# A change to a kernel

A Trainium2 kernel in raw Bass. Each change is traced through the code before it is run; then its result is given, and at the end why.

## The inputs

From the reference program:

~~~python
D_MODEL = 1024
BATCH = 1
SEQ = 256
DEPTH = 1
HEAD_DIM = 64
NSA_HEADS = 8
NSA_GROUPS = 2
NSA_REP = NSA_HEADS // NSA_GROUPS
CMP_BLOCK = 32
CMP_STRIDE = 16
CMP_HIDDEN = 256
SEL_BLOCK = 64
SEL_TOPK = 16
NSA_WINDOW = 512
NSA_QBLOCK = 128
SWA_HEADS = 8
SWA_KV_HEADS = 2
SWA_REP = SWA_HEADS // SWA_KV_HEADS
SWA_WINDOW = 128
SWA_QBLOCK = 128
D_FF = 4 * D_MODEL
NUM_BUCKETS = 32
MAX_DISTANCE = 1024
N_BIAS_HEADS = NSA_HEADS + SWA_HEADS
RMS_EPS = 1e-6
NSA_Q_DIM = NSA_HEADS * HEAD_DIM
NSA_KV_DIM = NSA_GROUPS * HEAD_DIM
SWA_Q_DIM = SWA_HEADS * HEAD_DIM
SWA_KV_DIM = SWA_KV_HEADS * HEAD_DIM
IN_SIZES = (NSA_Q_DIM,) + (NSA_KV_DIM,) * 6 + (3 * NSA_HEADS, SWA_Q_DIM, SWA_KV_DIM, SWA_KV_DIM, D_MODEL, D_MODEL)
IN_DIM = int(sum(IN_SIZES))
IN_OFFSETS = tuple(int(o) for o in np.cumsum(IN_SIZES)[:-1])
EPS = 1e-6
POOL_WINDOWS = (2, 4, 8, 16)
POOL_GROUPS = 4
POOL_WIDTH = D_MODEL // 2
POOL_GROUP_DIM = POOL_WIDTH // POOL_GROUPS
DN_HEADS = 8
CONV_WIDTH = 4
def setup_inputs(seed=0):
    out = dict(first_inputs(seed))
    for name, value in second_inputs(seed + 1).items():
        if name != "x":
            out[name + "_2"] = value
    return out
def setup_inputs(seed=0):
    import zlib
    import numpy as np
    out = dict(_drawn_inputs(seed))
    spreads = {}
    factors = {'attn_sinks': 6.288, 'dn_norm_w_2': 4.043, 'ffn_norm_w_2': 2.957}
    for name, (base, spread) in spreads.items():
        noise = np.random.default_rng([zlib.crc32(name.encode()), seed]).standard_normal(out[name].shape)
        drawn = base * np.exp(spread * noise) if base else spread * noise
        out[name] = jnp.asarray(drawn.astype(out[name].dtype))
    for name, factor in factors.items():
        out[name] = (out[name] * factor).astype(out[name].dtype)
    return out
~~~

## The kernel

This version passes the check below. Parts that the changes do not touch are left out, as marked.

~~~python
import concourse.bass as bass
from concourse import mybir
from contextlib import ExitStack
T = 256
D = 1024
EPS = 1e-6
UNITS = 465
KSL, KWN, QN0, KC, VC, TM, KSW, GA5, GB = 0, 1, 2, 6, 7, 8, 12, 30, 33
UPA, UPB, WO, MLP = 41, 45, 49, 57
XA, PGA, CK, CQVZ, PGA2, PU, PGB, DU, MX = 121, 125, 130, 138, 162, 165, 169, 177, 185
QU, DN, UP = 193, 209, 337
W1_AT = {15 + 2 * n: ("kv"[n // 4], n % 4) for n in range(8)}
# ... lines 13 to 21 left out
while _u < UP + 125:
    SLOTS.append((_u, _u + 1) if _u in PAIRS else (_u,))
    _u = SLOTS[-1][-1] + 1
SLOTS.append((UP + 125, UP + 126, UP + 127))
SLOT_OF = {u: s for s, units in enumerate(SLOTS) for u in units}
MLP_UNITS = [x for q in range(9) for x in (
    [("in", 4 * q + i) for i in range(4)] if q < 8 else []) + ([("out", q - 1, i) for i in range(4)] if q > 0 else [])]
HID = {x[1]: MLP + n for n, x in enumerate(MLP_UNITS) if x[0] == "in"}
OUT = {x[1:]: MLP + n for n, x in enumerate(MLP_UNITS) if x[0] == "out"}
CHAN = {CK + n: u for n, u in enumerate(
    [8 + h for h in range(8)] + [u for h in range(8) for u in (h, 16 + h, 24 + h)])}
# ... lines 33 to 38 stand in the diff
    if UPA + 6 <= u < UPA + 10:
        return 256
    if u == XA + 2:
# ... lines 42 to 46 left out
    if QU + 2 <= u < DN + 2:
        return 320
    return 384 if DN + 2 <= u < DN + 50 else 0
def bank_of(u):
# ... lines 51 to 75 left out
    def __init__(self, handle, steps, by=1):
        self.handle, self.by = handle, by
        self.order = list(steps)
        self.value = {s: by * (n + 1) for n, s in enumerate(self.order)}
        assert len(self.value) == len(self.order)
        self.told = 0
    def sent(self, step):
        assert self.order[self.told] == step, (step, self.order[self.told])
        self.told += 1
        return self.handle, self.by
    def at(self, step):
        return self.handle, self.value[step]
# ... lines 88 to 91 left out
    def until(self, unit, tick=0):
        while self.t < 4 * SLOT_OF[unit] + tick:
            yield
# ... lines 95 to 99 left out
def flat(x):
    return x.rearrange("p a b -> p (a b)")
# ... lines 102 to 105 left out
def half(tile):
    return slice(128 * tile, 128 * tile + 128)
def program(nc, I, out):
# ... lines 109 to 114 left out
    with ExitStack() as ctx:
        sb = lambda name, shape, dt: ctx.enter_context(nc.sbuf_tensor(name, shape, dt))
        steps = lambda name, order, by=1: Steps(ctx.enter_context(nc.semaphore(name)), order, by)
        big = sb("big", [128, 32768], F32)
        XW = sb("xw", [128, 8, 2 * T], F32R)
        GW = sb("gw", [128, 8, 2 * T], F32R)
        XH, XL, GH, GL = XW[:, :, 0:T], XW[:, :, T:2 * T], GW[:, :, 0:T], GW[:, :, T:2 * T]
        RR, RW = 4, 3
        raw = sb("raw", [128, RR, 1024], F32)
        WH = sb("wh", [128, RW, 1024], F32R)
        WL = sb("wl", [128, RW, 1024], F32R)
# ... lines 126 to 128 left out
        ET = misc[:, 0:512].rearrange("p (n t) -> p n t", n=2)
        GATE = misc[:, 512:768]
        IOTA = misc[:, 768:896]
        RS2 = misc[:, 896:900]
# ... lines 133 to 138 stand in the diff
        n = 0
        for name, w in (("mix_pre", 8), ("mix_post", 8), ("mlp_pre", 8), ("mlp_post", 8), ("mix2", 8), ("ffn", 8),
# ... lines 141 to 158 left out
        TMP = A.take(1024, T)
# ... lines 160 to 193 left out
        S = [A.take(512, T) for i in range(6)]
# ... lines 195 to 201 left out
        HRS = Z[:, 328:330]
# ... lines 203 to 205 left out
        HT = [TMP[:, i, :] for i in range(3)]
# ... lines 207 to 250 left out
        U1, U2K, UPOS, UJ = (SMALL[:, 256 * (7 + i):256 * (8 + i)].bitcast(U32).rearrange("p (t h k) -> p t h k", t=2,
                                                                                         k=16) for i in range(4))
# ... lines 253 to 259 stand in the diff
        halves = [(0, 0), (0, 1), (1, 0), (1, 1)]
        load = [steps(f"load{i}", range(i, UNITS, RR), 16) for i in range(RR)]
        early = [steps(f"early{i}", [i], 16) for i in range(2)]
        hi = steps("hi", halves + list(range(2, UNITS)))
        lo = steps("lo", halves + list(range(2, UNITS)))
        lop = steps("lo_pool", [u for u in range(UNITS) if lo_share(u)])
        unit = steps("unit", range(UP + 125))
# ... lines 267 to 278 stand in the diff
        for u in range(UP):
            if TM <= u < KSW or u in W1_AT or (MLP <= u < XA and MLP_UNITS[u - MLP][0] == "out"):
                continue
            bank_before[u] = _last.get(bank_of(u))
            _last[bank_of(u)] = u
# ... lines 284 to 351 left out
        rqD = steps("relu_sq", range(32))
# ... lines 353 to 434 left out
        tkD = steps("topk", [x for h in range(8) for x in [(h, tile, y) for tile in range(2) for y in TOP] + [
            (h, "uj"), (h, "upos")] + ([(h - 1, "red", k) for k in range(2)] if h else []) + [(h, "eq", k) for k in range(2)]]
            + ["max", "sub", (7, "red", 0), (7, "red", 1), "sum", "recip", "gate"])
        tkG = steps("topk_pool", [(h, x) for h in range(8) for x in ("pos", "f1", "j", "f2", "mul0", "mul1")])
        tkP = steps("topk_pe", ["ids", "gate"])
# ... lines 440 to 447 stand in the diff
        dnG = steps("down_pool", range(BUILD - DN, 128))
        puA = steps("part_hi", range(128))
        puD = steps("part_lo", range(128))
        oP = steps("out_pe", [(tile, k) for tile in range(2) for k in range(2)])
        fnA = steps("final_act", [(tile, x) for tile in range(2) for x in ("sq0", "sq1", "scale")])
        fnD = steps("final_dve", [(tile, x) for tile in range(2) for x in ("a", "g", "b", "scale")])
# ... lines 454 to 478 left out
        def due(first):
            return min(first + (2 if first == MLP + 63 else 3), UNITS)
        with nc.Block() as block:
# ... lines 482 to 575 left out
                        e.wait_ge(*(fnD if k else fnA).at((tile, "scale")))
# ... lines 577 to 580 left out
            def _(e):
                clock = Clock()
                def mm(o, a, b, first=True, last=True):
                    return e.matmul(o, a, b, start=first, stop=last, skip_group_check=True)
# ... lines 585 to 588 left out
                def lo_ready(u):
                    e.wait_ge(*lo.at(u))
                    if lo_share(u):
                        e.wait_ge(*lop.at(u))
# ... lines 593 to 607 left out
                def low_ready(u, k):
# ... lines 609 to 620 left out
                    elif MLP <= u < XA and MLP_UNITS[u - MLP][0] == "out" and MLP_UNITS[u - MLP][2] == 0:
                        e.wait_ge(*hD.at(4 * MLP_UNITS[u - MLP][1] + k))
                def bank_ready(u):
                    if bank_before.get(u) is not None:
                        e.wait_ge(*evacuated(bank_before[u]))
                    if u == QS_AT[0]:
                        e.wait_ge(*tmA.at((1, "gate")))
                    if u == OUT[0, 3]:
                        e.wait_ge(*stA.at(2))
                    if u == QU + 3:
                        e.wait_ge(*ogD.at(3))
                    if u == DN + 6:
                        e.wait_ge(*scA.at(6))
                def products(u, o, xh, xl, k0=0, first=True, last=True):
                    wh, wl = WH[:, u % RW, :], WL[:, u % RW, :]
                    nk = 8 if o.shape[-1] == T else 4
                    n = 0
                    for g in range(8 // nk):
                        t = o[:, T * g:T * g + T]
                        for k in range(nk):
                            c = half(k * 8 // nk + g)
                            if n == 0:
                                if first:
                                    bank_ready(u)
                                e.wait_ge(*hi.at(u))
                            if g == 0:
                                high_ready(u, k)
                            mm(t, wh[:, c], xh[:, k0 + k, :], first and n == 0, False)
                            if g == 0:
                                low_ready(u, k)
                            mm(t, wh[:, c], xl[:, k0 + k, :], False, False)
                            if n == 0:
                                lo_ready(u)
                            z = mm(t, wl[:, c], xh[:, k0 + k, :], False, last and k == nk - 1)
                            n += 1
                            if n == 8:
# ... lines 657 to 662 stand in the diff
                        for u in units:
                            o = banks[bank_of(u)][:, 0:T]
                            wh, wl = WH[:, u % RW, c], WL[:, u % RW, c]
                            if k == 0:
                                bank_ready(u)
                            if u < 2 and k % 4 == 0:
                                e.wait_ge(*hi.at((u, k // 4)))
                            elif k == 0:
                                e.wait_ge(*hi.at(u))
                            high_ready(u, k)
                            mm(o, wh, xh[:, k, :], k == 0, False)
# ... lines 674 to 680 left out
                            if k == 7:
                                z.then_inc(*unit.sent(u))
                        if k % 2:
                            yield
                def compress(u):
# ... lines 686 to 692 left out
                    e.wait_ge(*hi.at(u))
# ... lines 694 to 724 left out
                def expert_up(u):
# ... lines 726 to 729 left out
                    for tile in range(2):
# ... lines 731 to 742 left out
                        if tile == 1:
                            z.then_inc(*unit.sent(u))
                        yield
                        yield
                def last_expert_up():
                    for tile, k, n in [(0, 0, 125), (0, 1, 125), (0, 0, 126), (0, 1, 126), (0, 0, 127), (0, 1, 127)] + [
# ... lines 749 to 752 left out
                        if tile == 0 and k == 0:
                            e.wait_ge(*hi.at(u))
# ... lines 755 to 763 left out
                def stage(units):
# ... lines 765 to 770 left out
                        return products_and_compress(units)
                    if TM <= u < KSW:
# ... lines 773 to 778 stand in the diff
                    if PU <= u < PGB:
                        return products(u, b[:, :], XH, XL)
                    if MLP <= u < XA and MLP_UNITS[u - MLP][0] == "out":
                        q = MLP_UNITS[u - MLP][1]
                        return products(u, b[:, :], GH, GL, 4 * (q % 2), q == 0, q == 7)
                    if CK <= u < DU or MX <= u < QU or DN <= u:
# ... lines 785 to 882 left out
                def values(s):
                    tile, kind, c, g, heads, n, run = geometry(s)
                    nb = tile + 1
                    v = 128 * kind + 64 * g
                    if c == 0:
                        e.wait_ge(*(afD.at((run - 1, "scale")) if run else biD.at(0)))
                    if s == 0:
                        e.wait_ge(*tmA.at((1, "gate")))
                    e.wait_ge(*atC.at(s))
                    for m, h in enumerate(heads):
                        for j in range(nb):
                            z = columns(banks[6][:, 64 * h:64 * h + 64], PTS[s % 4][:, half(m * nb + j)],
                                        V[:, j, v:v + 64], j == 0, j == nb - 1)
                    z.then_inc(*atV.sent(s))
# ... lines 897 to 1041 left out
                def delta_side():
                    for x in QUADS:
                        yield from clock.until(CK + AT[x] // 4, AT[x] % 4)
                        four(x)
# ... lines 1046 to 1067 left out
                def topk_side():
                    b = banks[7]
                    yield from clock.until(QU + 61, 0)
                    e.wait_ge(*tkD.at((7, "red", 1)))
                    e.wait_ge(*scA.at(7))
                    for tile in range(2):
                        for n, src in enumerate((FP, FJ)):
                            z = e.transpose(b[:, 256 * n + 128 * tile:256 * n + 128 * tile + 128],
                                            src[:, tile, :, :].rearrange("p h k -> p (h k)"), ident[:, :])
                    z.then_inc(*tkP.sent("ids"))
                    yield from clock.until(QU + 61, 3)
                    e.wait_ge(*tkD.at("gate"))
                    e.wait_ge(*tkA.at("ids"))
                    for tile in range(2):
                        z = e.transpose(b[:, half(tile)], TS[:, tile, :, :].rearrange("p h k -> p (h k)"), ident[:, :])
                    z.then_inc(*tkP.sent("gate"))
                def build_side():
                    for g in range(NB):
                        yield from clock.until(BUILD + g, 0)
                        b = banks[(2, 7)[g % 2]]
# ... lines 1088 to 1097 stand in the diff
                    u = units[0]
                    if u in (MLP, XA):
                        turn(1 if u == MLP else 3)
# ... lines 1101 to 1112 left out
            def _(e):
                clock = Clock()
                at = {"split": 0, "evac": 0, "after": 0}
                def act(o, x, f, **kw):
                    return e.activation(o, x, f, **kw)
                def split(end):
                    while at["split"] < end:
                        u = at["split"]
                        at["split"] += 1
                        if u < 2:
                            for k in range(2):
                                w = slice(512 * k, 512 * k + 512)
                                e.wait_ge(*(load[u] if k else early[u]).at(u))
                                act(WH[:, u, w], raw[:, u, w], AF.Copy).then_inc(*hi.sent((u, k)))
                        else:
                            e.wait_ge(*load[u % RR].at(u))
                            if u >= RW:
                                e.wait_ge(*unit.at(u - RW))
                            act(WH[:, u % RW, :], raw[:, u % RR, :], AF.Copy).then_inc(*hi.sent(u))
                def unscaled(n, c, gain):
                    act(XH[:, c, :], H[:, c, :], AF.Copy, scale=gain[:, c:c + 1]).then_inc(*xhi.sent((n, c)))
# ... lines 1134 to 1137 left out
                def spread(n):
                    e.wait_ge(*stP.at((n, "spread")))
                    act(RSB, banks[BANK_STAT[n]][:, T:2 * T], AF.Copy).then_inc(*stA.sent(n))
# ... lines 1141 to 1148 left out
                def evac(u):
                    b = banks[bank_of(u)]
                    ps = b[:, 0:T]
                    if u == KSW - 1:
                        e.wait_ge(*unit.at(u))
                        e.wait_ge(*hrD.at(0))
                        for tile in range(2):
                            b = banks[(2, 0)[tile]]
                            act(V[:, tile, :], b[:, 0:384], AF.Copy,
                                scale=RS2[:, 2 + tile:3 + tile]).then_inc(*tmA.sent((tile, "v")))
                            act(GT[:, tile, :], b[:, 384:408], AF.Tanh,
                                scale=HRS[:, tile:tile + 1]).then_inc(*tmA.sent((tile, "gate")))
                    elif WO <= u < MLP:
                        c = u - WO
                        e.wait_ge(*unit.at(u))
                        square(1, c, ps)
                        act(Y[:, c, :], ps, AF.Copy).then_inc(*evA.sent(u))
                    elif MLP <= u < XA and MLP_UNITS[u - MLP][0] == "in":
                        n = MLP_UNITS[u - MLP][1]
# ... lines 1168 to 1174 stand in the diff
                        for k in range(2):
                            square(3, 2 * i + k, b[:, T * k:T * k + T])
                    elif u in CHAN and CHAN[u] < 24:
                        x = CHAN[u]
                        n = CONV_AT[x]
                        e.wait_ge(*unit.at(u))
                        if n >= 3:
                            e.wait_ge(*siA.at(CONV[n - 3]))
                        act(CT[n % 3], ps, AF.Copy, scale=COL["conv"][:, 4 * x + 3:4 * x + 4]).then_inc(*cvA.sent(x))
                    elif u in CHAN:
                        e.wait_ge(*unit.at(u))
                        act(SZ[:, CHAN[u] - 24, :], ps, AF.Silu).then_inc(*evA.sent(u))
                    elif PGA2 <= u < PU:
                        e.wait_ge(*unit.at(u))
                        act(GA2[:, 5 + u - PGA2, :], ps, AF.Tanh, scale=0.5).then_inc(*evA.sent(u))
                    elif PGB <= u < DU:
                        e.wait_ge(*unit.at(u))
                        act(GB2[:, u - PGB, :], ps, AF.Tanh, scale=0.5).then_inc(*evA.sent(u))
# ... lines 1193 to 1199 stand in the diff
                            e.wait_ge(*evD.at(QU + 15))
                        if m < T:
                            z = act(ACTS[:, n, m:T], ps[:, m:T], AF.Gelu)
                        if m > 0:
                            if n > BUILD - DN:
# ... lines 1205 to 1210 stand in the diff
                        e.wait_ge(*evD.at(u))
                        act(x, x, AF.Tanh, scale=0.5).then_inc(*thA.sent(u))
                    elif UPB <= u < WO:
# ... lines 1214 to 1216 left out
                        act(XH[:, k, :], SA[:, k, :], AF.Copy, scale=0.5).then_inc(*yA.sent(i))
                    elif MLP <= u < XA and MLP_UNITS[u - MLP][0] == "in":
                        n = MLP_UNITS[u - MLP][1]
                        e.wait_ge(*rqD.at(n))
                        if n >= 8:
                            e.wait_ge(*unit.at(OUT[n // 4 - 2, 3]))
                        act(GH[:, n % 8, :], HT[n % 3], AF.Copy).then_inc(*hA.sent(n))
                    elif PGA <= u < CK:
                        c = u - PGA
                        e.wait_ge(*evD.at(u))
                        act(GA2[:, c, :], GA2[:, c, :], AF.Tanh, scale=0.5).then_inc(*t2A.sent(c))
# ... lines 1228 to 1237 left out
                    elif DU <= u < MX:
                        c = u - DU
                        e.wait_ge(*mgD.at(c))
                        act(GH[:, c, :], GB2[:, c, :], AF.Copy, scale=0.5).then_inc(*mgA.sent(c))
# ... lines 1242 to 1353 left out
                def scaled_side(n):
                    for c in range(8):
                        if n == 4:
                            while clock.t < PACE[c + 1]:
                                yield
                        else:
                            yield from clock.until(QU + 3 + (c + 1) // 4, (c + 1) % 4)
                        if n == 4 and c == 3:
                            e.wait_ge(*baP.at("ba"))
                        e.wait_ge(*gsM.at((n, c)))
                        act(GH[:, c, :], TMP[:, c % 2, :], AF.Copy).then_inc(*ghi.sent((n, c)))
                def pool_side():
                    for g in range(4):
                        n = AT["pool", g] + 1
                        yield from clock.until(CK + n // 4, n % 4)
                        e.wait_ge(*qdP.at(("pool", g)))
                        act(XH[:, g, :], side_bank["pool", g][:, 0:T], AF.Copy,
                            scale=COL["pool_scale"][:, g:g + 1]).then_inc(*plA.sent(g))
                def copy_four(x):
# ... lines 1373 to 1390 left out
                    else:
                        act(VN[:, 8 * i + 1:8 * i + 8:2, :], b, AF.Copy).then_inc(*reA.sent(x))
# ... lines 1393 to 1404 left out
                def delta_side():
                    for n in range(-12, 190):
                        yield from clock.until(CK + n // 4, n % 4)
                        for x in QUADS:
                            if AT[x] == n - 1 and x[0] in ("y", "v0", "s", "o0", "v1"):
                                copy_four(x)
                        for i in range(2):
                            if n == REC[i] + 9:
                                squares(i, 0)
                            if n == REC[i] + 20:
                                squares(i, 1)
                        for i in range(4):
                            if n == ORD[i // 2] + 5 + 4 * (i % 2):
                                k = slice(2 * i, 2 * i + 2)
                                e.wait_ge(*ogD.at(i))
                                act(XH[:, k, :], tokens(VB[:, 4 * i:4 * i + 4, :]), AF.Copy).then_inc(*ogA.sent(i))
                def topk_side():
                    yield from clock.until(QU + 58, 0)
                    e.wait_ge(*tkD.at("sub"))
                    act(TS, TS, AF.Exp).then_inc(*tkA.sent("exp"))
                    yield from clock.until(QU + 61, 3)
                    e.wait_ge(*tkP.at("ids"))
                    act(ET, banks[7][:, :].rearrange("p (n t) -> p n t", n=2), AF.Copy).then_inc(*tkA.sent("ids"))
# ... lines 1428 to 1450 stand in the diff
                    if n == 0:
                        e.wait_ge(*foD.at(NB - 1))
                        e.wait_ge(*fiA.at(NB - 1))
                    if n >= BUILD - DN:
                        e.wait_ge(*dnG.at(n))
                    if n >= 8:
                        e.wait_ge(*unit.at(UP + n - 8))
                    act(XH[:, s, :], ACTS[:, n, :], AF.Copy).then_inc(*puA.sent(n))
                def up_side():
                    for n in range(128):
                        yield from clock.until(DN + 125 + n, 3)
                        up_high(n)
                e.wait_ge(*one.at("ones"))
                act(misc[:, 0:1], ones[:, 0:1], AF.Copy)
                e.wait_ge(*s_cols.at(0))
                for c in range(8):
# ... lines 1467 to 1469 left out
                    if c == 1:
                        split(1)
                    if c == 3:
                        split(2)
                split(3)
# ... lines 1475 to 1481 stand in the diff
                    if u == MX:
                        split(due(u))
                    if u in FEATURES_AT:
                        features(FEATURES_AT[u])
                    if u == XA - 2:
                        e.wait_ge(*unit.at(OUT[6, 3]))
                        e.wait_ge(*s_l2.at("inv"))
                        act(BAWH, BAW, AF.Copy).then_inc(*bwA.sent(0))
                    if u > QU + 4 and u % 2 == 0 and u < QU + 21:
# ... lines 1491 to 1496 stand in the diff
                        turn(1 if u == MLP else 3)
                    split(due(u))
# ... lines 1499 to 1503 left out
                for tile in range(2):
# ... lines 1505 to 1512 left out
                    act(O[:, tile, 0:512], O[:, tile, 0:512], AF.Copy, scale=fs[:, 3:4]).then_inc(*fnA.sent((tile, "scale")))
            @block.vector
            def _(e):
                clock = Clock()
                at = {"split": 0, "evac": 0, "after": 0}
                def tt(o, a, b, f):
                    return e.tensor_tensor(o, a, b, f)
                def stt(o, a, s, b, f, g):
                    return e.scalar_tensor_tensor(o, a, s, b, f, g)
                def split(end):
                    while at["split"] < end:
                        u = at["split"]
                        at["split"] += 1
                        if u < 2:
                            for k in range(2):
                                w = slice(512 * k, 512 * k + 512)
                                e.wait_ge(*hi.at((u, k)))
                                tt(WL[:, u, w], raw[:, u, w], WH[:, u, w].bitcast(F32), ALU.subtract).then_inc(*lo.sent((u, k)))
                        else:
                            w = slice(0, 1024 - lo_share(u))
                            e.wait_ge(*hi.at(u))
                            tt(WL[:, u % RW, w], raw[:, u % RR, w], WH[:, u % RW, w].bitcast(F32),
                               ALU.subtract).then_inc(*lo.sent(u))
# ... lines 1536 to 1574 left out
                def evac(u):
                    b = banks[bank_of(u)]
                    ps = b[:, 0:T]
                    if u in (KC, VC):
# ... lines 1579 to 1581 left out
                        tt(dst[64:128, 1, 0:256], ps[64:128, :], RSB[64:128, :], ALU.mult).then_inc(*evD.sent(u))
                    elif u in W1_AT:
                        return
                    elif u < TM or KSW <= u < UPA:
# ... lines 1586 to 1594 left out
                        e.wait_ge(*unit.at(u))
# ... lines 1596 to 1599 left out
                        tt(dst, ps, RSB, ALU.mult).then_inc(*evD.sent(u))
                    elif u == KSW - 1:
                        e.wait_ge(*tmA.at((1, "gate")))
                        e.tensor_scalar(GS, GT, 1.0, 0.5, ALU.add, ALU.mult).then_inc(*gtD.sent(0))
                    elif UPA <= u < UPB:
                        i = u - UPA
                        g = flat(SA[:, 2 * i:2 * i + 2, :])
                        e.wait_ge(*unit.at(u))
                        e.wait_ge(*thA.at(GA_AT[2 * i + 1]))
                        stt(g, g, 1.0, b[:, :], ALU.add, ALU.mult).then_inc(*evD.sent(u))
                    elif UPB <= u < WO:
                        i = u - UPB
                        g, s = flat(SB[:, 2 * i:2 * i + 2, :]), flat(SA[:, 2 * i:2 * i + 2, :])
                        e.wait_ge(*unit.at(u))
                        e.wait_ge(*thA.at(GB + 2 * i + 1))
                        if i > 1:
                            e.wait_ge(*upD.at(i - 2))
# ... lines 1617 to 1622 stand in the diff
                        tt(HT[n % 3], HT[n % 3], HT[n % 3], ALU.mult).then_inc(*rqD.sent(n))
                    elif MLP <= u < XA and MLP_UNITS[u - MLP][1] == 7:
                        i = MLP_UNITS[u - MLP][2]
# ... lines 1626 to 1630 left out
                    elif XA <= u < CK:
                        dst = XAT[:, u - XA, :] if u < PGA else GA2[:, u - PGA, :]
                        e.wait_ge(*unit.at(u))
                        if u == XA:
                            e.wait_ge(*stA.at(4))
                        tt(dst, ps, RSB, ALU.mult).then_inc(*evD.sent(u))
# ... lines 1637 to 1646 left out
                    elif PU <= u < PGB:
                        i = u - PU
                        g = flat(GA2[:, 2 * i:2 * i + 2, :])
                        e.wait_ge(*unit.at(u))
                        if i == 0:
                            e.wait_ge(*t2A.at(4))
                            e.wait_ge(*evA.at(PU - 1))
                        stt(g, g, 1.0, b[:, :], ALU.add, ALU.mult).then_inc(*evD.sent(u))
# ... lines 1655 to 1776 left out
                           ST[:, tile, 3, :, None].broadcast_to([128, 8, 64]), ALU.mult).then_inc(*csD.sent(("scale", tile)))
                        e.wait_ge(*csD.at(("scale", tile)))
                        e.wait_ge(*afD.at((2 * tile + 1, "add")))
# ... lines 1780 to 1812 left out
                        tt(r, r, GS[:, tile, 8 + 8 * kind:16 + 8 * kind], ALU.mult).then_inc(*afD.sent((run, "gate")))
# ... lines 1814 to 1818 left out
                        tt(OB[:, tile, :, :], o, sc, ALU.mult).then_inc(*afD.sent((run, "scale")))
                    elif kind == 0:
                        tt(OA[:, tile, :, :], o, sc, ALU.mult).then_inc(*afD.sent((run, "scale")))
# ... lines 1822 to 1824 left out
                        tt(OA[:, tile, :, :], OA[:, tile, :, :], TMPO, ALU.add).then_inc(*afD.sent((run, "add")))
# ... lines 1826 to 1854 left out
                def scaled_side(n):
                    gain = COL["mix2" if n == 4 else "ffn"]
                    for c in range(9):
                        if n == 4:
                            while clock.t < PACE[c]:
                                yield
                        else:
                            yield from clock.until(QU + 3 + c // 4, c % 4)
                        if c < 8:
                            e.wait_ge(*stA.at(n))
                            if c > 1:
                                e.wait_ge(*glo.at((n, c - 2)))
                            stt(TMP[:, c % 2, :], H[:, c, :], gain[:, c:c + 1], RSB, ALU.mult,
                                ALU.mult).then_inc(*gsM.sent((n, c)))
                        if c:
                            e.wait_ge(*ghi.at((n, c - 1)))
                            tt(GL[:, c - 1, :], TMP[:, (c - 1) % 2, :], GH[:, c - 1, :].bitcast(F32),
                               ALU.subtract).then_inc(*glo.sent((n, c - 1)))
# ... lines 1873 to 2012 left out
                def delta_side():
# ... lines 2014 to 2066 left out
                def topk_side():
# ... lines 2068 to 2071 left out
                    for h in range(8):
# ... lines 2073 to 2094 left out
                        for n, (pos, room) in enumerate(((FP, SC[:, 4 * h:4 * h + 4, :]), (FJ, QP[:, 2 * h:2 * h + 2, :]))):
                            e.wait_ge(*tkG.at((h, "f1" if n == 0 else "f2")))
                            tt(flat(room).rearrange("p (t k i) -> p t k i", t=2, i=16),
                               pos[:, :, h, :, None].broadcast_to([128, 2, 16, 16]),
                               I16[:, None, None, :].broadcast_to([128, 2, 16, 16]),
                               ALU.is_equal).then_inc(*tkD.sent((h, "eq", n)))
# ... lines 2101 to 2106 left out
                    e.wait_ge(*tkA.at("exp"))
# ... lines 2108 to 2111 left out
                    tt(TS, TS, R8[:, :, :, None].broadcast_to([128, 2, 8, 16]), ALU.mult).then_inc(*tkD.sent("gate"))
                def build_fold_side():
                    for g in range(NB):
                        yield from clock.until(BUILD + g, 1)
# ... lines 2116 to 2122 stand in the diff
                        tt(x, x, banks[(2, 7)[g % 2]][:, :].rearrange("p (t e) -> p e t", e=128)[:, 0:n, :],
# ... lines 2124 to 2138 stand in the diff
                        s = (n + 4) % 8
                        e.wait_ge(*puA.at(n))
                        tt(XL[:, s, :], ACTS[:, n, :], XH[:, s, :].bitcast(F32), ALU.subtract).then_inc(*puD.sent(n))
# ... lines 2142 to 2144 left out
                for c in range(8):
                    unscaled(0, c, COL["mix_pre"])
                    if c == 1:
                        split(1)
                    if c == 3:
# ... lines 2150 to 2156 stand in the diff
                    if u == MX:
                        split(due(u))
# ... lines 2159 to 2176 left out
                for tile in range(2):
# ... lines 2178 to 2188 left out
                    stt(O[:, tile, 512:1024], banks[4 + 2 * tile][:, :], fs[:, 3:4], FW[:, 512:1024], ALU.mult,
                        ALU.mult).then_inc(*fnD.sent((tile, "scale")))
            @block.gpsimd
            def _(e):
                clock = Clock()
                at = {"split": 0, "evac": 0}
                def tt(o, a, b, f):
                    return e.tensor_tensor(o, a, b, f)
                def split(end):
                    while at["split"] < end:
                        u = at["split"]
                        at["split"] += 1
                        if lo_share(u):
                            w = slice(1024 - lo_share(u), 1024)
                            e.wait_ge(*hi.at(u))
                            tt(WL[:, u % RW, w], raw[:, u % RR, w], WH[:, u % RW, w].bitcast(F32),
                               ALU.subtract).then_inc(*lop.sent(u))
# ... lines 2206 to 2247 left out
                def pool_side():
# ... lines 2249 to 2308 left out
                def delta_side():
# ... lines 2310 to 2336 left out
                def topk_side():
                    for h in range(8):
                        t = 26 * h + 23
                        yield from clock.until(QU + 5 + t // 4, t % 4)
                        e.wait_ge(*tkD.at((h, "upos")))
                        e.tensor_copy(FP[:, :, h, :], UPOS[:, :, h, :]).then_inc(*tkG.sent((h, "pos")))
                        e.tensor_copy(F1[:, :, h, :], U1[:, :, h, :]).then_inc(*tkG.sent((h, "f1")))
                        e.tensor_copy(FJ[:, :, h, :], UJ[:, :, h, :]).then_inc(*tkG.sent((h, "j")))
                        e.tensor_copy(F2[:, :, h, :], U2K[:, :, h, :]).then_inc(*tkG.sent((h, "f2")))
                        for n, (idx, room) in enumerate(((F1, SC[:, 4 * h:4 * h + 4, :]), (F2, QP[:, 2 * h:2 * h + 2, :]))):
                            yield
                            x = flat(room).rearrange("p (t k i) -> p t k i", t=2, i=16)
                            e.wait_ge(*tkD.at((h, "eq", n)))
                            e.wait_ge(*tkG.at((h, "f2")))
                            tt(x, x, idx[:, :, h, None, :].broadcast_to([128, 2, 16, 16]),
                               ALU.mult).then_inc(*tkG.sent((h, f"mul{n}")))
# ... lines 2353 to 2481 left out
~~~

## The check

Each version is built for the chip and then run in the instruction-level simulator with its race detector on. The run must end, and the outputs must be finite and agree with the reference within bounds. A version can fail by a data race, a semaphore race, a deadlock, NaN or inf, wrong values, a read of memory that it has not written, or a refusal by the build. The simulator fills memory that was never written with NaN and refuses most reads of bytes that still belong to an earlier tile.

## Change 1, to the kernel above

~~~diff
--- before.py
+++ after.py
@@ -33,6 +33,7 @@
 UNIT_OF_CHAN = {u: n for n, u in CHAN.items()}
 CONV = [u for u in CHAN.values() if u < 24]
 CONV_AT = {u: n for n, u in enumerate(CONV)}
+WIDE = [u for u in HID.values() if u >= MLP + 2] + [u for u in range(DN + 39, UP)]
 def lo_share(u):
     if TM + 2 <= u < UPA + 6:
         return 448
@@ -133,6 +134,7 @@
         RS4 = misc[:, 900:902]
         VG = [misc[:, 900:1028], misc[:, 1028:1156], ones[:, :], ident[:, :]]
         TG = misc[:, 1156:1412]
+        LOWS = TG
         cols = sb("cols", [128, I["cols"].shape[1]], F32)
         banks = [ctx.enter_context(nc.psum_tensor(f"bank{i}", [128, 512], F32)) for i in range(8)]
         COL = {}
@@ -253,7 +255,7 @@
         S8 = SMALL[:, 2816:2832].rearrange("p (t h) -> p t h", t=2)
         R8 = SMALL[:, 2832:2848].rearrange("p (t h) -> p t h", t=2)
         I16 = SMALL[:, 2848:2864]
-        HOT = [flat(XW[:, 2 * r:2 * r + 2, :]).rearrange("p (t n i) -> p t n i", n=2, i=128) for r in range(4)]
+        HOT = [XW[:, r, :].rearrange("p (t i) -> p t i", i=128) for r in range(4)]
         FW = big[:, 0:1024]
         O = big[:, 1024:3072].rearrange("p (t d) -> p t d", t=2)
         FS = big[:, 3072:3082]
@@ -267,12 +269,16 @@
         evD = steps("ev_dve", [u for u in range(DN) if u < TM or (KSW <= u < WO and u not in W1_AT) or XA <= u < CK or PU <= u < PGB or u >= DU])
         evA = steps("ev_act", [u for u in range(UP) if WO <= u < MLP or u in HID.values()
                                or (u in CHAN and CHAN[u] >= 24) or PGA2 <= u < PU or PGB <= u < DU or u >= DN])
+        lowA = steps("low_copied", [u for u in WIDE if u >= DN])
+        joined = steps("halves_joined", WIDE)
         tmA = steps("tm_act", [(tile, x) for tile in range(2) for x in ("v", "gate")])
         cvA = steps("conv_act", CONV)
         cvD = steps("conv_dve", [(u, j) for u in CONV for j in (2, 1, 0)])
         def evacuated(u):
             if u in CHAN and CHAN[u] < 24:
                 return cvD.at((CHAN[u], 0))
+            if u in WIDE and u < XA:
+                return joined.at(u)
             return evD.at(u) if u in evD.value else evA.at(u)
         bank_before = {}
         _last = {}
@@ -440,8 +446,7 @@
         tkA = steps("topk_act", ["exp", "ids", "gate"])
         NB = T // 4
         BUILD = DN + 54
-        hotD = steps("hot", range(NB))
-        vgA = steps("vg", [(g, j) for g in range(NB) for j in range(4)])
+        hotD = steps("hot", [(g, j, k) for g in range(NB) for j in range(4) for k in range(2)])
         buP = steps("build_pe", [(g, j) for g in range(NB) for j in range(4)])
         foD = steps("fold", range(NB))
         fiA = steps("fill", range(NB))
@@ -657,6 +662,21 @@
                                 z.then_inc(*unit.sent(u))
                             if n % 2 == 0:
                                 yield
+                def wide_products(u, x):
+                    wh, wl = WH[:, u % RW, :], WL[:, u % RW, :]
+                    o = banks[bank_of(u)]
+                    bank_ready(u)
+                    e.wait_ge(*hi.at(u))
+                    for k in range(8):
+                        c = half(k)
+                        mm(o[:, :], wh[:, c], x[:, k, :], k == 0, k == 7)
+                        if k == 0:
+                            lo_ready(u)
+                        z = mm(o[:, 0:T], wl[:, c], x[:, k, 0:T], False, k == 7)
+                        if k == 7:
+                            z.then_inc(*unit.sent(u))
+                        if k % 2:
+                            yield
                 def two_products(units, xh, xl):
                     for k in range(8):
                         c = half(k)
@@ -773,6 +793,8 @@
                         return by_token(u)
                     if u >= UP:
                         return expert_up(u)
+                    if u in WIDE:
+                        return wide_products(u, XW if u < XA else GW)
                     b = banks[bank_of(u)]
                     if UPA <= u < WO:
                         return products(u, b[:, :], GH, GL, 0 if u < UPB else 4)
@@ -1088,10 +1110,10 @@
                         if g == 0:
                             e.wait_ge(*evA.at(DN + 45))
                         if g > 1:
-                            e.wait_ge(*fiA.at(g - 2))
+                            e.wait_ge(*foD.at(g - 2))
                         for j in range(4):
-                            e.wait_ge(*vgA.at((g, j)))
-                            mm(b[:, half(j)], HOT[g % 4][:, j, 0, :].bitcast(F32), VG[j]).then_inc(*buP.sent((g, j)))
+                            e.wait_ge(*hotD.at((g, j, 1)))
+                            mm(b[:, half(j)], HOT[g % 4][:, j, :].bitcast(F32), VG[j]).then_inc(*buP.sent((g, j)))
                 clock.sides += [bias_side(), compress_side(), compressed_side(), attention_side(), mlp_stat_side(), gates_side(),
                                 delta_side(), residual_side(), topk_side(), build_side()]
                 for units in SLOTS[:-1]:
@@ -1168,7 +1190,10 @@
                         e.wait_ge(*unit.at(u))
                         if n >= 3:
                             e.wait_ge(*hD.at(n - 3))
-                        act(HT[n % 3], ps, AF.Relu).then_inc(*evA.sent(u))
+                        if u in WIDE:
+                            act(HT[n % 3], b[:, T:2 * T], AF.Copy).then_inc(*evA.sent(u))
+                        else:
+                            act(HT[n % 3], ps, AF.Relu).then_inc(*evA.sent(u))
                     elif MLP <= u < XA and MLP_UNITS[u - MLP][1] == 7:
                         i = MLP_UNITS[u - MLP][2]
                         e.wait_ge(*unit.at(u))
@@ -1193,7 +1218,10 @@
                     elif DN <= u < UP:
                         n = u - DN
                         m = min(max(4 * (u + 1 - BUILD), 0), T)
-                        e.wait_ge(*unit.at(u))
+                        if u in WIDE:
+                            e.wait_ge(*joined.at(u))
+                        else:
+                            e.wait_ge(*unit.at(u))
                         if n == 0:
                             e.wait_ge(*rsP.at(3))
                             e.wait_ge(*glo.at((5, 7)))
@@ -1205,6 +1233,13 @@
                                 e.wait_ge(*dnG.at(n - 1))
                             z = act(TG[:, 0:m], ps[:, 0:m], AF.Gelu)
                         z.then_inc(*evA.sent(u))
+                def low_half(u):
+                    if u - 1 in lowA.value:
+                        e.wait_ge(*joined.at(u - 1))
+                    if u > BUILD:
+                        e.wait_ge(*dnG.at(u - 1 - DN))
+                    e.wait_ge(*unit.at(u))
+                    act(LOWS, banks[bank_of(u)][:, T:2 * T], AF.Copy).then_inc(*lowA.sent(u))
                 def after(u):
                     if u in GA_AT or GB <= u < UPA:
                         x = SA[:, GA_AT.index(u), :] if u < GB else SB[:, u - GB, :]
@@ -1428,23 +1463,12 @@
                     yield from clock.until(QU + 62, 2)
                     e.wait_ge(*tkP.at("gate"))
                     act(GATE, banks[7][:, 0:256], AF.Copy).then_inc(*tkA.sent("gate"))
-                def build_scale_side():
-                    for g in range(NB):
-                        yield from clock.until(BUILD - 1 + g, 1)
-                        e.wait_ge(*hotD.at(g))
-                        if g == 0:
-                            e.wait_ge(*tkA.at("gate"))
-                        for j in range(4):
-                            if g:
-                                e.wait_ge(*buP.at((g - 1, j)))
-                            act(VG[j], HOT[g % 4][:, j, 1, :].bitcast(F32), AF.Copy,
-                                scale=GATE[:, 4 * g + j:4 * g + j + 1]).then_inc(*vgA.sent((g, j)))
                 def build_fill_side():
                     for g in range(NB):
                         yield from clock.until(BUILD + g, 2)
                         n = BUILD + g - DN
                         g4 = banks[(2, 7)[g % 2]][:, :].rearrange("p (t e) -> p e t", e=128)
-                        e.wait_ge(*foD.at(g))
+                        e.wait_ge(*buP.at((g, 3)))
                         act(ACTS[:, n:128, 4 * g:4 * g + 4], g4[:, n:128, :], AF.Copy).then_inc(*fiA.sent(g))
                 def up_high(n):
                     s = (n + 4) % 8
@@ -1475,7 +1499,7 @@
                 for c in range(8):
                     square(0, c, H[:, c, :])
                 clock.sides += [compress_side(), compressed_side(), attention_side(), mlp_stat_side(), gates_side(), scaled_side(4),
-                                pool_side(), delta_side(), scaled_side(5), topk_side(), build_scale_side(), build_fill_side(),
+                                pool_side(), delta_side(), scaled_side(5), topk_side(), build_fill_side(),
                                 up_side()]
                 for s, units in enumerate(SLOTS):
                     u = units[0]
@@ -1491,6 +1515,9 @@
                         h = (u - QU - 5) // 2
                         e.wait_ge(*scP.at(h))
                         act(flat(SC[:, 4 * h:4 * h + 4, :]), banks[(2, 7)[h % 2]][:, :], AF.Copy).then_inc(*scA.sent(h))
+                    if u - 1 in lowA.value:
+                        low_half(u - 1)
+                        split(due(u))
                     if u not in HELD:
                         catch_up(s, u in FLUSH)
                     if u in (MLP, XA):
@@ -1617,6 +1644,16 @@
                         stt(YB[i % 2], g, 1.0, b[:, :], ALU.add, ALU.mult).then_inc(*evD.sent(u))
                         e.wait_ge(*evD.at(u))
                         tt(s, s, YB[i % 2], ALU.add).then_inc(*upD.sent(i))
+                    elif u in WIDE and u < XA:
+                        n = MLP_UNITS[u - MLP][1]
+                        x = HT[n % 3]
+                        e.wait_ge(*evA.at(u))
+                        tt(x, ps, x, ALU.add).then_inc(*joined.sent(u))
+                        e.wait_ge(*joined.at(u))
+                        stt(x, x, 0.0, x, ALU.max, ALU.mult).then_inc(*rqD.sent(n))
+                    elif u in WIDE:
+                        e.wait_ge(*lowA.at(u))
+                        tt(ps, ps, LOWS, ALU.add).then_inc(*joined.sent(u))
                     elif MLP <= u < XA and MLP_UNITS[u - MLP][0] == "in":
                         n = MLP_UNITS[u - MLP][1]
                         e.wait_ge(*evA.at(u))
@@ -2116,7 +2153,7 @@
                         n = BUILD + g - DN
                         t = slice(4 * g, 4 * g + 4)
                         x = ACTS[:, 0:n, t]
-                        e.wait_ge(*buP.at((g, 3)))
+                        e.wait_ge(*fiA.at(g))
                         e.wait_ge(*evA.at(DN + n - 1))
                         if g:
                             e.wait_ge(*dnG.at(n - 1))
@@ -2124,15 +2161,21 @@
                            ALU.mult).then_inc(*foD.sent(g))
                 def build_hot_side():
                     for g in range(NB):
-                        yield from clock.until(BUILD - 2 + g, 1)
+                        yield from clock.until(BUILD - 1 + g, 1)
                         if g == 0:
                             e.wait_ge(*tkA.at("ids"))
+                            e.wait_ge(*tkA.at("gate"))
                             e.wait_ge(*unit.at(DN - 1))
                         if g >= 4:
                             e.wait_ge(*buP.at((g - 4, 3)))
-                        tt(HOT[g % 4], IOTA[:, None, None, :].broadcast_to([128, 4, 2, 128]),
-                           ET[:, :, 4 * g:4 * g + 4].rearrange("p n t -> p t n")[:, :, :, None].broadcast_to([128, 4, 2, 128]),
-                           ALU.is_equal).then_inc(*hotD.sent(g))
+                        for j in range(4):
+                            t = 4 * g + j
+                            e.tensor_scalar(HOT[g % 4][:, j, :], IOTA, ET[:, 0, t:t + 1], None,
+                                            ALU.is_equal).then_inc(*hotD.sent((g, j, 0)))
+                            if g:
+                                e.wait_ge(*buP.at((g - 1, j)))
+                            e.tensor_scalar(VG[j], IOTA, ET[:, 1, t:t + 1], GATE[:, t:t + 1],
+                                            ALU.is_equal, ALU.mult).then_inc(*hotD.sent((g, j, 1)))
                 def up_side():
                     for n in range(128):
                         yield from clock.until(DN + 125 + n, 3)
@@ -2150,7 +2193,7 @@
                         split(2)
                 split(3)
                 clock.sides += [bias_side(), half_rs_side(), compress_side(), compressed_side(), attention_side(), mlp_stat_side(), gates_side(),
-                                scaled_side(4), delta_side(), scaled_side(5), topk_side(), build_fold_side(), build_hot_side(),
+                                scaled_side(4), delta_side(), scaled_side(5), topk_side(), build_hot_side(), build_fold_side(),
                                 up_side()]
                 for s, units in enumerate(SLOTS):
                     u = units[0]
~~~

### Trace

**Step 1. Hunks in order.**
- `WIDE`: hidden MLP units from `MLP + 2`, and `DN+39..UP-1` (248..336).
- `LOWS = TG`: `misc[:, 1156:1412]`.
- `HOT`: four tiles `XW[:, r, :]`, each 4×128.
- Semaphores: `lowA` and `joined` added, `hotD` now 512 steps, `vgA` removed; `evacuated` uses `joined` for MLP.
- `wide_products`: PE, 512-column bank output.
- PE build: waits `foD(g-2)` and `hotD((g, j, 1))`.
- ACT evac: low half into `HT` or `LOWS`; `low_half`; scale side removed; fill waits `buP`.
- DVE: joins, fold waits `fiA`, hot side builds HOT and VG and starts one slot later.

**Step 2. Arithmetic of the wide product.** `mm(o[:, :], wh[:, c], x[:, k, :], k == 0, k == 7)` writes 512 fp32 columns, one 2 KiB bank. XW is `[XH | XL]`, so columns 0:256 take wh·xh and 256:512 take wh·xl. `mm(o[:, 0:T], wl[:, c], ...)` adds wl·xh. At k=0 the start flag clears the bank's bits and the write sets all 512 columns, so the second product accumulates. At k=7 the stop flag comes before one more accumulate; the Trainium skill's PSUM page says `last_mm` has no observable effect, and `mm` skips the group check. The sum of halves is the old three-product result.

**Step 3. Missing `high_ready` and `low_ready`.** Could unit 59 read an XW chunk not yet written? Units 57 and 58 still use the old routines with waits for every k. The PE queue has already passed those waits. Unit 248 reads GW, and earlier DN units, which go through the narrow routines, precede it. The GH/GL selection for DN is unprinted, but evac at n=0 waits `glo.at((5, 7))`, consistent with GW as operand.

**Step 4. MLP evacuation.** For unit 59, n=2: ACT waits `unit(59)`, copies columns 256:512 to `HT[2]`, sends `evA`. DVE waits `evA`, adds `ps`, sends `joined(59)`, waits for it, then computes max(x,0)·x and sends `rqD(2)`. At n=3, ACT waits `hD(0)` before reusing `HT[0]`, as before. The bank is still read by DVE after `evA`; does the next owner know? `evacuated` returns `joined.at(u)` for these units, so `bank_ready` covers it. Only one PSUM input enters each DVE instruction. A side waiting directly on `evA` of a hidden unit is not seen; some sides are left out.

**Step 5. DN join.** For u=248, ACT in slot 249 runs `low_half(248)`: 247 is not in `lowA`, it waits `unit(248)` and copies into LOWS. DVE waits `lowA(248)`, performs `tt(ps, ps, LOWS, ALU.add)` as a 4-byte PSUM write, and sends `joined`. ACT evac waits `joined(248)` before Gelu. In slot 250, `low_half(249)` waits `joined(248)` before overwriting LOWS. Bank reuse waits `evA`, which follows `joined`.

TG is shared. At u=263, m=4, Gelu writes `TG[:, 0:4]` after `joined(263)`. `low_half(264)` has 264 > BUILD, so it waits `dnG(54)`, unit 263's Pool multiply; `dnG` starts at 54, so the key exists. At u=336 it waits `dnG(126)`. At u=263 no Pool reader precedes. The order on LOWS closes.

**Step 6. Can `low_half` deadlock?** `low_half(264)`, in slot 265, needs `dnG(54)`, hence evac(263) issued by ACT in slot 264. In the old order ACT's fill for g at slot BUILD+g tick 2 waited `foD(g)`, which waits `evA(BUILD+g-1)`. The passing order therefore needs ACT to issue evac(BUILD+g-1) before that tick, so evacuation has no lag from slot 263 to 326. Slots 327 to 337 depend on HELD and `catch_up`, which are left out. Slots must be single there for `low_half(u - 1)` to hit every unit; PAIRS is left out. The added `split(due(u))` in slot u fills weights to u+2, needing `unit(u-1)`, just waited for.

**Step 7. Joins against top-k.** Slot 254 is QU+61. PE at tick 3 waits `tkD("gate")`. If DVE reached that only after evac(255), a cycle through `lowA(255)` and `unit(255)` would arise. The DVE clock lines for `gate` and `tkA.at("exp")` are left out. ACT produces `exp` at slot 251 tick 0, after evac(250) needs DVE's join in slot 251. This remains an unseen timing, with no printed conflict. Bank 7 is used full-width by top-k; `bank_of` is unprinted, though build g=0 waits `evA(DN + 45)`, which now includes the join.

**Step 8. Hot and VG.** DVE first runs g=0 at slot 262, tick 1. `tkA("ids")` and `tkA("gate")` guard ET and GATE. VG[3] is `ident`: its gate transposes finished before `tkP("gate")`, which ACT waited on before sending `tkA("gate")`. VG[2] is `ones`; earlier PE reads are covered by the same in-order completion. VG[0] begins on RS4; RS4's readers are unprinted. XW is free by `unit.at(DN - 1)`.

For g=1, j=0, `HOT[1]` is new and VG[0] waits `buP((0,0))`. For g=4, HOT[0] waits `buP((0,3))`. For g=63, the tile is HOT[3] with `buP((59,3))`, and tokens are 252..255. Increments follow (g,j,0),(g,j,1), the list order, on the in-order DVE queue. PE waits the second, covering both. VG is (iota == ET[:,1,t])·gate, equal to the old scaling. Both pointer scalars lie in `misc`, so their dtype matches; all operands are SBUF `[P,1]` or `[P,128]`.

**Step 9. Fill before fold.** Fill g=0 writes rows 54..127, columns 0:4, after `buP((0,3))`. Fold g=0 changes rows 0..53, disjoint. PE at g=2 reuses bank 2 after `foD(0)`, and fold waited `fiA(0)`, so both readers are finished and never overlap on the bank. Did fill lose an order against old readers of those rows? `buP((0,3))` follows `hotD((0,3,1))`, issued by DVE after top-k, whose chain includes Pool's index copies. Row 54's Gelu starts at column 4, disjoint from fill. Losing the implied `dnG(n-1)` is harmless: Pool's target row n-1 is outside the fill.

**Step 10. Cycle among hot, fold, fill.** In slot 263 tick 1 DVE runs hot(1), waiting `buP(0,·)` from PE tick 0, which of the three needs only hot(0), and then fold(0), waiting fill(0) from ACT tick 2. Fill needs `buP`. ACT evac(262) needs `joined(262)`. ACT's printed loop calls `catch_up` before `turn`; DVE's is unprinted, and with the same order the join precedes fold. At g=63, `buP(63)` needs `foD(61)`, already issued. `up_high(0)` still waits both final folds and fills before overwriting XH.

**Step 11. Weighing.** No printed line gives a race, bad operand or wrong sum. The riskiest new access is LOWS sharing TG with Pool's multiply, closed by `e.wait_ge(*dnG.at(u - 1 - DN))` and `joined.at(u - 1)`. The main residual is a deadlock around the unseen top-k clocks or DVE evacuation order, then a side trusting `evA` on an MLP bank. The forecast is a pass.

Verdict before the run: it passes the check (chance of passing: 77 in 100).

### Result

The version passed the check. It also gave the right result on a Trainium2 chip.

## Why change 1 passed

A near version failed with a data race:

~~~text
PsumBankConflict: PSUM bank conflict (core 0): DVE READ(bank2) and the earlier Activation READ(bank2) both use PSUM bank 2, partitions 0-31, and nothing orders them: the earlier instruction is Activation instruction #798 and engine DVE is only synchronized with Activation instructions through #797.
Prior Instruction I-15261 : ACT Activation wait:S[build_pe]>=4 out=[dt.float32@big_set+13824:[[32768, 128], [256, 74], [1, 4]]] in=[dt.float32@bank2_set+54:[[512, 128], [1, 74], [128, 4]], 0, 1, 0] func=ActivationFunctionType.Copy  update:S[fill]++1
[cut]
~~~

From that version to this one:

~~~diff
--- before.py
+++ after.py
@@ -1111,5 +1111,4 @@
                             e.wait_ge(*evA.at(DN + 45))
                         if g > 1:
-                            e.wait_ge(*fiA.at(g - 2))
                             e.wait_ge(*foD.at(g - 2))
                         for j in range(4):
@@ -2155,5 +2154,5 @@
                         t = slice(4 * g, 4 * g + 4)
                         x = ACTS[:, 0:n, t]
-                        e.wait_ge(*buP.at((g, 3)))
+                        e.wait_ge(*fiA.at(g))
                         e.wait_ge(*evA.at(DN + n - 1))
                         if g:
~~~

The easiest place to break is the double reading of one build bank. For g=0, ACT's fill reads columns of bank 2 into rows 54..127 of `ACTS`, and DVE's fold reads the same bank for rows 0..53. The destinations are disjoint, but the bank and partitions are shared.

The near version's fold waited `e.wait_ge(*buP.at((g, 3)))`, the event the fill also waits for, and not for the fill. Its message shows this pair: the prior ACT instruction has `wait:S[build_pe]>=4`, 74 rows (128 − 54), source offset 54 and update `S[fill]`. DVE was synchronized only through ACT #797, one short of that fill, #798.

Here the fold has `e.wait_ge(*fiA.at(g))`, so it starts after the fill completes. The kernel before the change had the reverse order: the fill waited `foD.at(g)`.

The deciding rule is in the Trainium skill's PSUM page and in the message: two engines may not touch one bank and quadrant at once, reads against reads included.

The new order makes no printed cycle, since the fill needs only `buP`. The shared `LOWS`/`TG` bytes are kept by `joined.at(u - 1)` and `dnG.at(u - 1 - DN)`.

The trace in hindsight. Step 9 decided it: it states that "fold waited `fiA(0)`", so the two readers "never overlap on the bank". Step 11 ranks `LOWS` on `TG` as the riskiest access and does not name the bank pair there, though step 9 had closed it. 

Steps 3, 6, 7, 8 and 10 leaned on left-out lines: the GW choice for the DN units, `PAIRS` and `HELD`, the DVE top-k clocks, `RS4`'s readers, and DVE's evacuation order. The simulator pass settles these doubts for the simulated program, and the chip run gave the right result. Step 4's doubt about a side trusting `evA` is settled likewise.

To carry over. When a change removes or reverses the wait between two engines that evacuate one PSUM bank, check that one reader still waits for the other's completion. A common wait on the producing matmul does not order the readers, even when they read disjoint columns.
